# A change to a kernel

A Trainium2 kernel in raw Bass. Each change is traced through the code before it is run; then its result is given, and at the end why.

## The inputs

From the reference program:

~~~python
D_MODEL = 1024
BATCH = 1
SEQ = 512
DEPTH = 1
CHUNK = 64
D_MIX = D_MODEL
D_POOL = D_MIX // 2
D_LRU = D_MIX - D_POOL
POOL_WINDOWS = (2, 4, 8, 16)
POOL_GROUPS = len(POOL_WINDOWS)
POOL_GW = D_POOL // POOL_GROUPS
LRU_HEADS = 8
LRU_HD = D_LRU // LRU_HEADS
CONV_W = 4
LRU_C = 8.0
PEER_HEADS = 8
PEER_NKEYS = 128
PEER_N = PEER_NKEYS * PEER_NKEYS
PEER_DKEY = 256
PEER_TOPK = 16
PEER_BLOCK = 128
LN_EPS = 1e-5
ALPHA = (2.0 * DEPTH) ** 0.25
BETA = (8.0 * DEPTH) ** -0.25
kernel_name = "hybrid_pool_rglru_peer_deepnorm_adaln"
_drawn_inputs = setup_inputs
def setup_inputs(seed: int = 0) -> dict:
    key = jax.random.key(seed)
    ks = jax.random.split(key, 32)
    f32 = jnp.float32
    D = D_MODEL
    L = DEPTH
    def nrm(k, shape, s):
        return jax.random.normal(k, shape, f32) * s
    gate_slots = jnp.repeat(jnp.array([0.0, 0.0, 1.0, 0.0, 0.0, 1.0], f32), D)
    a_c = jax.random.uniform(ks[15], (L, D_LRU), f32, 0.9, 0.999)
    a0 = a_c ** (1.0 / LRU_C)
    return {
        "x": nrm(ks[0], (BATCH, SEQ, D), 1.0),
        "c": nrm(ks[1], (BATCH, D), 1.0),
        "ln0_g": 1.0 + nrm(ks[2], (D,), 0.02),
        "ln0_b": nrm(ks[3], (D,), 0.02),
        "ada_w": nrm(ks[4], (L, D, 6 * D), 0.2 * D ** -0.5),
        "ada_b": gate_slots + nrm(ks[5], (L, 6 * D), 0.02),
        "w_in": nrm(ks[6], (L, D, D_POOL + 2 * D_LRU), D ** -0.5),
        "pool_w": nrm(ks[7], (L, POOL_GROUPS, POOL_GW, POOL_GW), POOL_GW ** -0.5),
        "pool_scale": 1.0 + nrm(ks[8], (L, D_POOL), 0.02),
        "conv_w": nrm(ks[9], (L, CONV_W, 1, D_LRU), CONV_W ** -0.5),
        "conv_b": nrm(ks[10], (L, D_LRU), 0.02),
        "lru_wa": nrm(ks[11], (L, LRU_HEADS, LRU_HD, LRU_HD), LRU_HD ** -0.5),
        "lru_ba": nrm(ks[12], (L, LRU_HEADS, LRU_HD), 0.02),
        "lru_wx": nrm(ks[13], (L, LRU_HEADS, LRU_HD, LRU_HD), LRU_HD ** -0.5),
        "lru_bx": nrm(ks[14], (L, LRU_HEADS, LRU_HD), 0.02),
        "lru_lambda": jnp.log(a0) - jnp.log1p(-a0),
        "w_out": nrm(ks[16], (L, D_MIX, D), BETA * D_MIX ** -0.5),
        "ln1_g": 1.0 + nrm(ks[17], (L, D), 0.02),
        "ln1_b": nrm(ks[18], (L, D), 0.02),
        "peer_wq": nrm(ks[19], (L, D, PEER_HEADS * PEER_DKEY), D ** -0.5),
        "peer_k1": nrm(ks[20], (L, PEER_NKEYS, PEER_DKEY // 2), (PEER_DKEY // 2) ** -0.5),
        "peer_k2": nrm(ks[21], (L, PEER_NKEYS, PEER_DKEY // 2), (PEER_DKEY // 2) ** -0.5),
        "peer_u": nrm(ks[22], (L, PEER_N, D), D ** -0.5),
        "peer_v": nrm(ks[23], (L, PEER_N, D), BETA),
        "ln2_g": 1.0 + nrm(ks[24], (L, D), 0.02),
        "ln2_b": nrm(ks[25], (L, D), 0.02),
    }
def setup_inputs(seed=0):
    import zlib
    import numpy as np
    out = dict(_drawn_inputs(seed))
    spreads = {}
    factors = {'lru_ba': 19.445, 'lru_bx': 5.725, 'ln2_g': 8.167, 'ln2_b': 8.021, 'pool_scale': 2.791}
    for name, (base, spread) in spreads.items():
        noise = np.random.default_rng([zlib.crc32(name.encode()), seed]).standard_normal(out[name].shape)
        drawn = base * np.exp(spread * noise) if base else spread * noise
        out[name] = __import__('jax').numpy.asarray(drawn.astype(out[name].dtype))
    for name, factor in factors.items():
        out[name] = (out[name] * factor).astype(out[name].dtype)
    return out
~~~

## The kernel

This version passes the check below. Parts that the changes do not touch are left out, as marked.

~~~python
from contextlib import ExitStack
import concourse.bass as bass
from concourse import mybir
from concourse.alu_op_type import AluOpType as ALU
F32 = mybir.dt.float32
F32R = mybir.dt.float32r
F16 = mybir.dt.float16
U32 = mybir.dt.uint32
ACT = mybir.ActivationFunctionType
AX = mybir.AxisListType
P = 128
D = 1024
KD = D // P
S = 512
TB = S // P
NMOD = 6
WINDOWS = (2, 4, 8, 16)
NG = len(WINDOWS)
CONV_W = 4
H = 8
DK = 256
NK = 128
K = 16
PICKS = H * K
CHUNK_C = 512
PIECES = ([("ada", j) for j in range(4)] + [("win", 1), ("ada", 4), ("ada", 5), ("win", 0), ("ada", 6), ("ada", 7)]
          + [("win", 2), ("ada", 8), ("ada", 9), ("wout", 0), ("wout", 1), ("ada", 10)]
          + [("wq", 0), ("ada", 11), ("wq", 1), ("wq", 2), ("wq", 3)])
GATE_PIECES = (4, 5, 10, 11)
SLOTS = 4
SLOT_OF = [n % SLOTS for n in range(len(PIECES) - 5)] + [0, 3, 1, 2, 3]
CAND_A = 4 * K
CAND = CAND_A + (K - 4) * 4
LN_EPS = 1e-5
ALPHA = 2.0 ** 0.25
LRU_C = 8.0
DROPPED = -3.0e38
PAD_P = max(WINDOWS)
PAD_C = 4
NT = NK
# ... lines 41 to 50 stand in the diff
_n = 0
for _name, _w in (("c", 8), ("ada_b", 48), ("ln0_g", 8), ("ln0_b", 8), ("ln1_g", 8), ("ln1_b", 8),
                  ("pool_scale", 4), ("conv_b", 4), ("lru_ba", 4), ("lru_bx", 4), ("lam", 4),
                  ("conv_w", 16)):
    COLS[_name] = (_n, _n + _w)
    _n += _w
NCOLS = _n
ROWS = ("ln0_g", "ln0_b", "ln1_g", "ln1_b", "ln2_g", "ln2_b", "gate1_b", "gate2_b")
FIN_POOL = 3
BANKS_X = (2, 3, 4, 5)
BANKS_H = (4, 5, 0, 1)
NZ = 12
Y_BANKS = 6
BANKS_RANK = (7, 1)
BANKS_SCATTER = (7, 6)
AT_SCORES = (6, 12)
AT_EXP = 20
C_ID, C_IOTA, C_ONE, C_MEAN, C_EPS, C_CNT = 0, P, 2 * P, 3 * P, 3 * P + 1, 3 * P + 2
NCONST = C_CNT + NG * PAD_P
class Chain:
    def __init__(self, eng, sem, reg=None, per=0):
        self.eng, self.sem, self.reg, self.per, self.n = eng, sem, reg, per, 0
    def link(self, ins):
        ins.then_inc(self.sem, 1)
        self.n += 1
        self.eng.wait_ge(self.sem, self.n if self.reg is None else self.reg * self.per + self.n)
def build(nc, x, cols, rows, consts, ada_w, w_in, w_out, wq, pool_w, wa, wx, k1t, k2t, ut, v, out):
    ctx = ExitStack()
    with ctx:
# ... lines 80 to 83 left out
        gates = nc.dram_tensor("gates_dram", [NT // 2, P, NST, 2 * STAGE_T], F32, kind="Internal").ap()
        early = nc.dram_tensor("early_dram", [T_EARLY, P, S], F32, kind="Internal").ap()
# ... lines 86 to 100 left out
        hsum = sb("hsum", [P, H, KD])
        hmean = sb("hmean", [P, H, KD])
        h_hi = sb("h_hi", [P, KD, S], F32R)
        before = ExitStack()
        ARENA = 23552
        wbuf = before.enter_context(nc.sbuf_tensor("wbuf", [P, SLOTS * KD * CHUNK_C], F32))
        arena = before.enter_context(nc.sbuf_tensor("arena", [P, ARENA], F32))
        before.close()
        u_raw = sb("u_raw", [P, RT, KD, P])
        v_raw = sb("v_raw", [P, RT, D])
        early_in = sb("early_in", [P, RT, S])
        gate_in = sb("gate_in", [P, 2, NST, 2, STAGE_T])
# ... lines 113 to 116 left out
        u_hi, u_lo = (sb(n, [P, GT, KD, P], F32R) for n in ("u_hi", "u_lo"))
        h_lo = sb("h_lo", [P, KD, S], F32R)
        gelu_out = sb("gelu_out", [P, GT, S])
# ... lines 120 to 133 left out
        hT = wbuf[:, 3 * KD * CHUNK_C:].rearrange("p (k n) -> p k n", k=KD)
        piece_buf = wbuf[:, :].rearrange("p (s k n) -> p s k n", s=SLOTS, k=KD)
# ... lines 136 to 153 left out
        _, yT, gr, gi, wab, wxb = carve([(AFTER_Z,), (KD, S), (4, S), (4, S), (4, P), (4, P)])
# ... lines 155 to 160 left out
        stage_b, tail = carve([(NT, STAGE_T), (9 * P * TOK // 2 + S,)])
        stage = [wbuf[:, KD * CHUNK_C:3 * KD * CHUNK_C].rearrange("p (a b) -> p a b", a=NT), stage_b]
# ... lines 163 to 174 left out
        s_v = [sem(f"v_landed{n}") for n in range(RT)]
        s_g = [sem(f"gate_pair_landed{n}") for n in range(2)]
        s_early = [sem(f"early_landed{n}") for n in range(RT)]
# ... lines 178 to 199 left out
        s_hhi, s_hlo, s_uhi, s_ulo, s_vhi, s_vlo, s_whi, s_wlo, s_keyof = (
            sem(n) for n in ("h_hi_ready", "h_lo_ready", "u_hi_ready", "u_lo_ready", "v_hi_ready", "v_lo_ready",
                             "weighted_hi_ready", "weighted_lo_ready", "key_table_ready"))
        s_amm, s_act, s_w, s_vmm, s_acc, s_zacc, s_fsd, s_frs, s_fnorm, s_fing = (
# ... lines 204 to 236 left out
        def both_of(tables, at):
            return tables[:, :, bass.ds(at, TOK)].unsqueeze(2).to_broadcast([P, 2, P, TOK])
        def of(table, at):
            return table[:, bass.ds(at, TOK)].unsqueeze(1).to_broadcast([P, P, TOK])
        block = ctx.enter_context(nc.Block())
        @block.sync
        def _(sp):
            for tb in range(TB):
                sp.dma_start(xt[:, tb, :], x[tb * P:(tb + 1) * P, :]).then_inc(s_x[tb], 16)
            for n, (name, j) in enumerate(PIECES):
                slot = SLOT_OF[n]
                if (name, j) in (("win", 0), ("wq", 3)):
                    sp.wait_ge(s_hlo, KD if name == "win" else 2 * KD)
                if slot in SLOT_OF[:n]:
                    sp.wait_ge(*used_up(max(m for m in range(n) if SLOT_OF[m] == slot)))
                sp.dma_start(piece_buf[:, slot], src[name][j]).then_inc(s_piece[slot], 16)
            def load_u(i, c):
                tile = i * RT + (c + RT)
                sp.wait_ge(s_ulo, i * RT + (c + 1))
                sp.dma_start(u_raw[:, c % RT:c % RT + 1], ut[bass.ds(tile, 1)]
                             .rearrange("a p k n -> p a k n")).then_inc(s_u[c % RT], 16)
            def store_early(i, c):
                tile = i * RT + c
                sp.wait_ge(s_act, i * RT + (c + 1))
                sp.dma_start(early[bass.ds(tile, 1)].rearrange("a p n -> p a n"),
                             gelu_out[:, c % GT:c % GT + 1, :]).then_inc(s_spill[c % GT], 16)
            sp.wait_ge(s_wtlo, NZ + 4)
            for s in range(RT):
                sp.dma_start(u_raw[:, s], ut[s]).then_inc(s_u[s], 16)
            with sp.Fori(0, T_RANK // RT) as i:
                for s in range(RT):
                    load_u(i, s)
                    store_early(i, s)
            with sp.Fori(0, TB) as i:
                for s in range(RT):
                    load_u(i, T_RANK + s)
                    if s % 2:
                        block_of = i * 2 + s // 2
                        sp.wait_ge(s_scev, i * (P // 4) + (4 + (s // 2 + 1) * STAGE_T // 4))
                        sp.dma_start(gates[:, :, bass.ds(block_of, 1), :].rearrange("g p a n -> p g a n"),
                                     stage[s // 2].rearrange("p (g j a) t -> p g a (j t)", j=2, a=1)
                                     ).then_inc(s_stage[s // 2], 16)
                    store_early(i, T_RANK + s)
            sp.wait_ge(s_stage[0], 16 * (TB + 1))
            for s in range(2):
                sp.dma_start(v_raw[:, s, :], v[s]).then_inc(s_v[s], 16)
            for s in range(T_STORE):
                load_u(0, T_RANK + T_SCATTER + s)
                store_early(0, T_RANK + T_SCATTER + s)
                if s < RT:
                    sp.dma_start(early_in[:, s, :], early[s]).then_inc(s_early[s], 16)
                if s == RT - 1:
                    sp.wait_ge(s_stage[1], 16 * (TB + 1))
                    for g in range(2):
                        sp.dma_start(gate_in[:, g], gates[g].rearrange("p b (j t) -> p b j t", j=2)
                                     ).then_inc(s_g[g], 16)
            for s in range(2, RT):
# ... lines 294 to 323 stand in the diff
            sp.wait_ge(s_out, 16 * TB)
        @block.gpsimd
        def _(pool):
            def load_rows(g, b):
                for row, name in ((row_g, g), (row_b, b)):
                    r = ROWS.index(name)
                    pool.dma_start(row[:, :], rows[r:r + 1, :].to_broadcast([P, D])).then_inc(s_rows, 16)
            def load_gate_bias(name):
                r = ROWS.index(name)
                pool.dma_start(row_gate[:, :], rows[r:r + 1, :].to_broadcast([P, D])).then_inc(s_gatein, 16)
            for buf in (zp[:, :, 0:PAD_P], pa[:, :, 0:PAD_P], pb[:, :, 0:PAD_P], zx[:, :, 0:PAD_C], wab, wxb):
                pool.memset(buf, 0.0).then_inc(s_zero, 1)
            pool.wait_ge(s_zero, 6)
            for dst, w in ((wab, wa), (wxb, wx)):
                for o in range(2):
                    pool.dma_start(dst[64 * o:64 * o + 64, :, 64 * o:64 * o + 64],
                                   w[o::2].rearrange("c i j -> i c j")).then_inc(s_gatew, 16)
            pool.dma_start(pw, pool_w.rearrange("g i j -> i g j")).then_inc(s_gatew, 16)
            def affine(nth, n):
                if n == 0:
                    pool.wait_ge(s_tr, KD * (nth + 1))
                    pool.wait_ge(s_rows, 32 * (nth + 1))
                tb = n % TB
# ... lines 347 to 370 left out
            def centre(h):
                pool.wait_ge(s_hmean, h + 1)
                w = piece("wq", h // 2)[:, :, (h % 2) * DK:(h % 2 + 1) * DK]
                pool.tensor_tensor(w, w, hmean[:, h, :].unsqueeze(2).to_broadcast([P, KD, DK]), ALU.add
# ... lines 375 to 387 left out
            def split_u(i, c):
                pool.wait_ge(s_uhi, i * RT + (c + 1))
                pool.tensor_tensor(u_lo[:, c % GT], u_raw[:, c % RT], u_hi[:, c % GT].bitcast(F32), ALU.subtract
                                   ).then_inc(s_ulo, 1)
            def split_v(s, n):
                pool.wait_ge(s_vhi, n + 1)
                pool.tensor_tensor(v_lo[:, s, :], v_raw[:, s, :], v_hi[:, s, :].bitcast(F32), ALU.subtract
                                   ).then_inc(s_vlo, 1)
            split_u(0, 0)
            split_u(0, 1)
            pool.wait_ge(s_wtlo, NZ + 2 * H)
            pool.memset(acc[:, :, :], 0.0).then_inc(s_zacc, 1)
            for n in range(2 * TB):
                split_u(0, GT + n)
# ... lines 402 to 404 left out
            with pool.Fori(2 * TB // RT, T_RANK // RT - 1) as i:
                for s in range(RT):
                    split_u(i, GT + s)
            for n in range(T_RANK - RT, T_RANK - 1):
                split_u(0, GT + n)
            with pool.Fori(0, TB) as i:
                for step in range(2 * RT):
# ... lines 412 to 414 left out
                    if step % 2:
                        split_u(i, T_RANK + GT - 1 + step // 2)
            for n in range(T_EARLY - T_STORE - 1, T_EARLY):
                if n == T_EARLY - GT:
                    for s in range(GT):
                        split_v(s, s)
                split_u(0, GT + n)
            with pool.Fori(0, NT // RT - 1) as i:
                for c in range(GT, GT + RT):
                    split_v(c % RT, i * RT + c)
            for n in range(NT - GT, NT):
# ... lines 426 to 433 left out
        def _(act):
# ... lines 435 to 445 left out
            def modulate(nth, banks, scale, bias):
                act.wait_ge(s_sc, nth + 1)
                for k in range(KD):
                    act.wait_ge(s_tr, KD * nth + k + 1)
# ... lines 450 to 495 left out
            def queries(i, par, h, first):
                if not first:
# ... lines 498 to 508 left out
            def scores(par, h, first):
                act.wait_ge(s_smm, h + 1)
                if not first:
# ... lines 512 to 516 left out
            def hi_u(i, c):
                act.wait_ge(s_u[c % RT], i * 16 + 16 * (c // RT + 1))
                if c >= GT or not isinstance(i, int):
                    act.wait_ge(s_amm, i * RT + (c - (GT - 1)))
                act.activation(u_hi[:, c % GT], u_raw[:, c % RT], ACT.Copy).then_inc(s_uhi, 1)
            def early_gelu(i, c, banks):
                act.wait_ge(s_amm, i * RT + (c + 1))
                if c >= GT or not isinstance(i, int):
                    act.wait_ge(s_spill[c % GT], i * 32 + 16 * (c // GT))
                act.activation(gelu_out[:, c % GT, :], bank[banks[c % GT]][:, :], ACT.Gelu_apprx_tanh
                               ).then_inc(s_act, 1)
                hi_u(i, c + GT)
# ... lines 529 to 539 left out
            hi_u(0, 0)
            hi_u(0, 1)
# ... lines 542 to 550 left out
            rank_tiles(AT_EXP, T_TURN)
# ... lines 552 to 554 left out
                src_at = slice(0, S) if n < 2 else slice((n - 2) * S // 2, (n - 1) * S // 2)
                act.activation(dst, bank[n][:, src_at], ACT.Copy, scale=scale).then_inc(s_scev, 1)
            for n in range(T_TURN, T_RANK):
                early_gelu(0, n, BANKS_SCATTER)
            with act.Fori(0, TB) as i:
                for s in range(RT):
                    b = s // 2
                    if s % 2 == 0:
                        act.wait_ge(s_stage[b], i * 16 + 16)
                    for q in range(8):
                        act.wait_ge(s_scmm, i * (P // 4) + (4 + s * 8 + q + 1))
                        at = (s % 2) * 32 + 4 * q
                        dst = stage[b][:, :, at:at + 4].rearrange("p i t -> p t i")
                        act.activation(dst, bank[q % 4][:, :].rearrange("p (t i) -> p t i", t=4), ACT.Copy,
                                       scale=1.0 / GATE_UP).then_inc(s_scev, 1)
                    early_gelu(i, T_RANK + s, BANKS_SCATTER)
            def hi_v(s, landed, free):
                act.wait_ge(s_v[s], landed)
                if free is not None:
                    act.wait_ge(s_vmm, free)
                act.activation(v_hi[:, s, :], v_raw[:, s, :], ACT.Copy).then_inc(s_vhi, 1)
            for n in range(T_STORE):
                early_gelu(0, T_RANK + T_SCATTER + n, BANKS_SCATTER)
                if n == T_STORE - 3:
# ... lines 579 to 615 stand in the diff
                act.wait_ge(s_frs, tb + 1)
                act.activation(xt[:, tb, :], xt[:, tb, :], ACT.Identity, bias=nmean[:, tb:tb + 1],
                               scale=rstd[:, tb:tb + 1]).then_inc(s_fnorm, 1)
        @block.tensor
        def _(pe):
            def modulation(j):
                n = ada_order.index(j)
                pe.wait_ge(s_part, n + 1)
                if j in GATE_PIECES:
                    mm = pe.matmul(bank[(6, 3)[j % 2]][:, :], ones, part[:, n % 2, :], start=True, stop=True)
                else:
                    for m in range(4):
                        mm = pe.matmul(bank[7][:, 4 * j + m:4 * j + m + 1], part[:, n % 2, m * P:(m + 1) * P],
                                       ones[:, 0:1], start=True, stop=True)
                mm.then_inc(s_modmm, 1)
            def transposes(nth, banks, chunks=range(KD)):
                pe.wait_ge(s_ln, TB * (nth + 1))
                for k in chunks:
                    if k >= len(banks):
                        pe.wait_ge(s_h, KD * nth + k - len(banks) + 1)
                    for tb in range(TB):
                        mm = pe.transpose(bank[banks[k % len(banks)]][:, tb * P:(tb + 1) * P],
                                          xt[:, tb, k * P:(k + 1) * P], ident)
# ... lines 639 to 648 left out
            transposes(0, BANKS_X, range(4, KD))
            for n in range(12):
# ... lines 651 to 653 left out
                for k in range(KD):
                    if n == 0:
                        pe.wait_ge(s_hlo, k + 1)
                    mm = thrice(bank[n % 2][:, :], k, KD, ((u_hi[:, n % 2, k, :], u_lo[:, n % 2, k, :]),
# ... lines 658 to 682 left out
            def mixer_output(n, chunks):
                for k in chunks:
                    mm = pe.matmul(bank[n % Y_BANKS][:, :], yT[:, k, (n // 2) * P:(n // 2 + 1) * P],
                                   piece("wout", n % 2)[:, k, :], start=(k == 0), stop=(k == KD - 1))
# ... lines 687 to 690 left out
            for n in range(2 * TB):
                if n >= Y_BANKS:
                    pe.wait_ge(s_yres, n - Y_BANKS + 1)
                mixer_output(n, range(NG if n < Y_BANKS else 0, KD)).then_inc(s_ymm, 1)
# ... lines 695 to 698 left out
            def queries(par, h, first):
                for half in range(2):
                    pe.wait_ge(s_wtlo, NZ + 2 * h + half + 1)
                    if not first:
                        pe.wait_ge(s_qev, h * 2 + (half - 1))
                    for k in range(KD):
                        if first:
                            pe.wait_ge(s_hlo, KD + k + 1)
                        mm = thrice(bank[half][:, :], k, KD, ((u_hi[:, half, k, :], u_lo[:, half, k, :]),
                                                              (h_hi[:, k, :], h_lo[:, k, :])))
                    mm.then_inc(s_qmm, 1)
            def scores(par, h, first, var_at):
                pe.wait_ge(s_qev, h * 2 + 2)
                if not first:
# ... lines 713 to 725 left out
            pe.wait_ge(s_h, 2 * KD)
# ... lines 727 to 741 left out
            def expert_inputs(i, c, b, free, chunks=range(KD)):
                if 0 in chunks:
                    pe.wait_ge(s_ulo, i * RT + (c + 1))
                    if free is not None:
                        pe.wait_ge(s_act, free)
                for k in chunks:
                    mm = thrice(bank[b][:, :], k, KD, ((u_hi[:, c % GT, k, :], u_lo[:, c % GT, k, :]),
                                                       (h_hi[:, k, :], h_lo[:, k, :])))
                if KD - 1 in chunks:
                    mm.then_inc(s_amm, 1)
            pe.wait_ge(s_qev, 2 * H)
            for c in range(RT):
                if c == GT:
                    scores(1, H - 1, False, static_at(H - 1))
                expert_inputs(0, c, BANKS_RANK[c % GT], c - (GT - 1) if c >= GT else None)
            with pe.Fori(1, T_TURN // RT) as i:
                for c in range(RT):
                    expert_inputs(i, c, BANKS_RANK[c % GT], i * RT + (c - (GT - 1)))
            for c in range(T_TURN // RT * RT, T_TURN):
                expert_inputs(0, c, BANKS_RANK[c % GT], c - (GT - 1))
# ... lines 762 to 764 left out
            for n, (m, blocks) in enumerate(((e1, range(TB)), (e2, range(TB)), (wt, range(TB // 2)),
                                             (wt, range(TB // 2, TB)))):
                if n == 1:
                    pe.wait_ge(s_act, T_TURN)
# ... lines 769 to 777 left out
                    for t in range(4):
                        at, b = 4 * (q % 2) + t, q // 2
                        pe.matmul(bank[q][:, t * P:(t + 1) * P], onehot[b][:, 1, :, at], gate[b][:, 0, :, at],
                                  start=True, stop=False)
                        mm = pe.matmul(bank[q][:, t * P:(t + 1) * P], onehot[b][:, 1, :, at], gate[b][:, 1, :, at],
                                       start=False, stop=True)
                    mm.then_inc(s_scmm, 1)
            for c in range(T_TURN, T_RANK):
                expert_inputs(0, c, BANKS_SCATTER[c % GT], c - (GT - 1))
            with pe.Fori(0, TB) as i:
                for step in range(2 * RT):
                    scatter(i, step)
                    c = T_RANK + step // 2
                    expert_inputs(i, c, BANKS_SCATTER[c % GT], i * RT + (c - (GT - 1)),
                                  range((step % 2) * KD // 2, (step % 2 + 1) * KD // 2))
            for c in range(T_RANK + T_SCATTER, T_EARLY):
                expert_inputs(0, c, BANKS_SCATTER[c % GT], c - (GT - 1))
            def values(o, n, first, slots, j0=0, total=GT):
                t, d = slice(o // 2 * P, (o // 2 + 1) * P), slice(o % 2 * 512, (o % 2 + 1) * 512)
                if not first:
                    pe.wait_ge(s_acc, n - 3)
                for j, s in enumerate(slots, j0):
                    mm = thrice(bank[4 + o % 4][:, :], j, total, ((w_hi[:, s, t], w_lo[:, s, t]),
# ... lines 801 to 833 stand in the diff
                values(o, last + o, False, range(GT), 0, RT)
            pe.wait_ge(s_wlo, NT)
            pe.wait_ge(s_vlo, NT)
            for o in range(OUTS // 2):
                values(o, last + o, True, range(GT, RT), GT, RT)
            for o in range(OUTS // 2, OUTS):
                values(o, last + o, False, range(RT), 0, RT)
        @block.vector
        def _(ve):
            steps = Chain(ve, s_cv)
            link = steps.link
            def block_stats(tb):
                for b in range(2):
                    last = ve.bn_stats(st[:, tb, b, :], xt[:, tb, b * 512:(b + 1) * 512])
                link(last)
                ve.bn_aggr(mv[:, tb, :], st[:, tb, :, :]).then_inc(s_aggr, 1)
            def normalise(nth, tb):
                ve.wait_ge(s_sd, TB * nth + tb + 1)
                link(ve.reciprocal(rstd[:, tb:tb + 1], sd[:, tb:tb + 1]))
                ve.wait_ge(s_aggr, TB * nth + tb + 1)
                ve.tensor_scalar(xt[:, tb, :], xt[:, tb, :], mv[:, tb, 0:1], rstd[:, tb:tb + 1],
                                 ALU.subtract, ALU.mult).then_inc(s_ln, 1)
            def partial_modulation(j):
# ... lines 857 to 860 left out
                for k in range(KD):
# ... lines 862 to 868 left out
                    if k < KD - 1:
# ... lines 870 to 887 left out
            def low_input(nth, banks, scale, bias):
                ve.wait_ge(s_part, len(ada_order) if nth else 4)
                ve.wait_ge(s_sc, nth + 1)
                for k in range(KD):
                    ve.wait_ge(s_hhi, KD * nth + k + 1)
                    ve.tensor_scalar(hT[:, k, :], bank[banks[k % len(banks)]][:, :], scale[:, k:k + 1],
                                     bias[:, k:k + 1], ALU.mult, ALU.add).then_inc(s_h, 1)
                    ve.wait_ge(s_h, KD * nth + k + 1)
# ... lines 896 to 987 left out
            def head_means(i):
                for par in range(2):
                    w = piece_buf[:, bass.ds(i, 1), :, par * DK:(par + 1) * DK]
                    last = ve.tensor_reduce(hsum[:, bass.ds(i * 2 + par, 1), :], w, AX.X, ALU.add)
                return last
            def scaled_means(i):
                ve.tensor_scalar(hmean[:, bass.ds(i * 2, 1), :], hsum[:, bass.ds(i * 2, 1), :],
                                 -1.0 / DK, None, ALU.mult).then_inc(s_hmean, 1)
                ve.tensor_scalar(hmean[:, bass.ds(i * 2 + 1, 1), :], hsum[:, bass.ds(i * 2 + 1, 1), :],
# ... lines 997 to 1041 left out
            def route(par, h, chain):
# ... lines 1043 to 1060 left out
                ve.tensor_copy(vs[:, :, bass.ds(h * K, K)], c_val)
# ... lines 1062 to 1075 left out
                ve.tensor_reduce(e1[:, :, bass.ds(h * K, K)], ea, AX.X, ALU.add)
                ve.tensor_reduce(e2[:, :, bass.ds(h * K, K)], eb, AX.X, ALU.add).then_inc(s_e1e2, 1)
# ... lines 1078 to 1083 left out
            with ve.Fori(0, H // 2) as i:
# ... lines 1085 to 1100 left out
            link(ve.reciprocal(pk[:, 3, :], pk[:, 2, :]))
            ve.tensor_tensor(w4, v4, pk[:, 3, :].rearrange("p (t h) -> p t h", t=TB).unsqueeze(3).to_broadcast(full),
                             ALU.mult).then_inc(s_wt, 1)
            ve.wait_ge(s_scev, 4)
            for b in range(2):
                ve.sem_inc(s_stage[b], 16)
            ve.tensor_copy(wTh, wT).then_inc(s_keyof, 1)
            ve.wait_ge(s_keyof, 1)
            ve.tensor_tensor(wTl, wT, wTh, ALU.subtract).then_inc(s_keyof, 1)
            ve.wait_ge(s_keyof, 2)
            with ve.Fori(0, S // (2 * TOK)) as i:
                a, b = i * (2 * TOK), i * (2 * TOK) + TOK
                ve.wait_ge(s_scmm, i * 4 + 2)
                ve.tensor_tensor(onehot[0], key_of.unsqueeze(1).to_broadcast([P, 2, P, TOK]), both_of(iT, a),
                                 ALU.is_equal).then_inc(s_hot0, 1)
                ve.wait_ge(s_scmm, i * 4 + 4)
                ve.tensor_tensor(onehot[1][:, 0], key_of, of(i1T, b), ALU.is_equal).then_inc(s_hot1, 1)
                ve.wait_ge(s_hot0, i + 1)
                ve.tensor_tensor(gate[0], onehot[0][:, 0:1].to_broadcast([P, 2, P, TOK]), both_of(wThl, a),
                                 ALU.mult).then_inc(s_hot, 1)
                ve.tensor_tensor(onehot[1][:, 1], key_of, of(i2T, b), ALU.is_equal)
                ve.wait_ge(s_hot1, i + 1)
                ve.tensor_tensor(gate[1][:, 0], onehot[1][:, 0], of(wTh, b), ALU.mult).then_inc(s_hot, 1)
            def split_u(i, c):
# ... lines 1125 to 1139 stand in the diff
                if free is not None:
                    ve.wait_ge(s_vmm, free)
                ve.wait_ge(s_w, n + 1)
                ve.tensor_copy(w_hi[:, s, :], w_full[:, j, :]).then_inc(s_whi, 1)
                ve.wait_ge(s_whi, n + 1)
                ve.tensor_tensor(w_lo[:, s, :], w_full[:, j, :], w_hi[:, s, :].bitcast(F32), ALU.subtract
                                 ).then_inc(s_wlo, 1)
            def add_up(o, n):
# ... lines 1148 to 1181 stand in the diff
            ve.wait_ge(s_rows, 96)
            link = Chain(ve, s_cf).link
            for tb in range(TB):
                last = ve.tensor_tensor(acc[:, tb, :], acc[:, tb, :], row_gate[:, :], ALU.mult)
            link(last)
            for tb in range(TB):
# ... lines 1188 to 1195 stand in the diff
                link(ve.reciprocal(rstd[:, tb:tb + 1], sd[:, tb:tb + 1]))
                ve.scalar_tensor_tensor(out=nmean[:, tb:tb + 1], in0=mv[:, tb, 0:1], scalar=-1.0,
                                        in1=rstd[:, tb:tb + 1], op0=ALU.mult, op1=ALU.mult).then_inc(s_frs, 1)
            for tb in range(TB):
                for half in range(2):
                    o = 2 * tb + half
                    ve.wait_ge(s_vmm, last_sum + o + 1)
                    ve.tensor_tensor(w_full[:, half, :], bank[4 + o % 4][:, :], row_gate[:, half * 512:(half + 1) * 512],
                                     ALU.mult).then_inc(s_acc, 1)
                    piece_x = xt[:, tb, half * 512:(half + 1) * 512]
                    ve.wait_ge(s_acc, last_sum + o + 1)
                    link(ve.tensor_tensor(piece_x, piece_x, w_full[:, half, :], ALU.add))
                    last = ve.bn_stats(st[:, tb, half, :], piece_x)
                link(last)
                ve.bn_aggr(mv[:, tb, :], st[:, tb, :, :]).then_inc(s_ff, 1)
                if tb:
                    scale_and_bias(tb - 1)
            scale_and_bias(TB - 1)
            for tb in range(FIN_POOL, TB):
                ve.wait_ge(s_fnorm, tb + 1)
                link(ve.tensor_tensor(xt[:, tb, :], xt[:, tb, :], row_g[:, :], ALU.mult))
                ve.tensor_tensor(xt[:, tb, :], xt[:, tb, :], row_b[:, :], ALU.add).then_inc(s_fin[tb], 1)
STEPS_ROUTE = 13
def constants():
    import numpy as np
    a = np.zeros((P, NCONST), np.float32)
    a[:, C_ID:C_ID + P] = np.eye(P)
    a[:, C_IOTA:C_IOTA + P] = np.arange(P)
    a[:, C_ONE:C_ONE + P] = 1.0
    a[:, C_MEAN] = 1.0 / DK
    a[:, C_EPS] = LN_EPS
    for g, w in enumerate(WINDOWS):
        for t in range(PAD_P):
            a[:, C_CNT + g * PAD_P + t] = 1.0 / min(t + 1, w)
    return a
def kernel(x, c, ln0_g, ln0_b, ada_w, ada_b, w_in, pool_w, pool_scale, conv_w, conv_b,
           lru_wa, lru_ba, lru_wx, lru_bx, lru_lambda, w_out, ln1_g, ln1_b,
           peer_wq, peer_k1, peer_k2, peer_u, peer_v, ln2_g, ln2_b):
    import numpy as np
    import concourse.bacc as bacc
    from concourse.bass_utils import run_bass_kernel_spmd
    def chunks(a):
        return np.asarray(a).reshape(-1, P).T
    def pieces(w):
        w = np.asarray(w).reshape(KD, P, -1, CHUNK_C)
        return np.ascontiguousarray(w.transpose(2, 1, 0, 3))
    cols = np.concatenate([chunks(a) for a in (
        c, ada_b, ln0_g, ln0_b, ln1_g, ln1_b, pool_scale, conv_b, lru_ba, lru_bx, lru_lambda, conv_w)], axis=1)
    rows = np.stack([np.asarray(a).reshape(D) for a in (
        ln0_g, ln0_b, ln1_g, ln1_b, ln2_g, ln2_b, np.asarray(ada_b)[0, 2 * D:3 * D], np.asarray(ada_b)[0, 5 * D:])])
    arrays = {
        "x": np.asarray(x)[0], "cols": cols, "rows": rows, "consts": constants(),
# ... lines 1248 to 1254 stand in the diff
    nc = bacc.Bacc("TRN2", target_bir_lowering=False, num_devices=1)
    ins = {n: nc.dram_tensor(n + "_dram", a.shape, F32, kind="ExternalInput").ap() for n, a in arrays.items()}
    out = nc.dram_tensor("out_dram", (S, D), F32, kind="ExternalOutput").ap()
    build(nc, *(ins[n] for n in ("x", "cols", "rows", "consts", "ada_w", "w_in", "w_out", "wq", "pool_w",
                                 "wa", "wx", "k1t", "k2t", "ut", "v")), out)
    r = run_bass_kernel_spmd(nc, [{n + "_dram": a for n, a in arrays.items()}], core_ids=[0])
    return r.results[0]["out_dram"].reshape(1, S, D)
~~~

## The check

Each version is built for the chip and then run in the instruction-level simulator with its race detector on. The run must end, and the outputs must be finite and agree with the reference within bounds. A version can fail by a data race, a semaphore race, a deadlock, NaN or inf, wrong values, a read of memory that it has not written, or a refusal by the build. The simulator fills memory that was never written with NaN and refuses most reads of bytes that still belong to an earlier tile.

## Change 1, to the kernel above

~~~diff
--- before.py
+++ after.py
@@ -41,10 +41,12 @@
 GT = 2
 RT = 2 * GT
 OUTS = 2 * TB
+NGROUP = NT // GT
+LAST = NGROUP - GT
 TOK = 8
 STAGE_T = 64
 NST = S // STAGE_T
-T_TURN, T_RANK, T_SCATTER, T_STORE = 22, 24, 4 * TB, 8
+T_TURN, T_RANK, T_SCATTER, T_STORE = 22, 24, 4 * TB, 24
 T_EARLY = T_RANK + T_SCATTER + T_STORE
 GATE_UP = 2.0 ** 15
 COLS = {}
@@ -294,30 +296,43 @@
                 sp.dma_start(v_raw[:, s, :], v[s]).then_inc(s_v[s], 16)
             for s in range(GT):
                 sp.wait_ge(s_spill[s], 16 * T_EARLY // GT)
-            def load(i, with_u, with_early):
-                for s in range(RT):
-                    tile, pair = i * RT + (RT + s), i * 2 + (2 + s // 2)
-                    if with_u:
-                        load_u(i, s)
-                    sp.wait_ge(s_vlo, i * RT + (s + 1))
-                    sp.dma_start(v_raw[:, s:s + 1, :], v[bass.ds(tile, 1)].rearrange("a p n -> p a n")
-                                 ).then_inc(s_v[s], 16)
-                    if with_early or s % 2:
-                        sp.wait_ge(s_w, i * RT + (s + 1))
-                    if with_early:
-                        sp.dma_start(early_in[:, s:s + 1, :],
-                                     early[bass.ds(tile, 1)].rearrange("a p n -> p a n")
-                                     ).then_inc(s_early[s], 16)
-                    if s % 2:
-                        g = s // 2
-                        sp.dma_start(gate_in[:, g:g + 1].rearrange("p a b j t -> p a (b j t)"),
-                                     gates[bass.ds(pair, 1)].rearrange("a p b n -> p a (b n)")
-                                     ).then_inc(s_g[g], 16)
-            with sp.Fori(0, T_EARLY // RT - 1) as i:
-                load(i, False, True)
-            load(T_EARLY // RT - 1, False, False)
-            with sp.Fori(T_EARLY // RT, NT // RT - 1) as i:
-                load(i, True, False)
+            for s in range(GT + 1):
+                load_u(0, T_EARLY + s)
+            def load_group(i, r):
+                g = i * RT + r
+                if not isinstance(i, int) or T_EARLY + GT + 1 + g + RT < NT:
+                    load_u(i, T_EARLY + GT + 1 + r)
+                for j in range(GT):
+                    s = (GT * (r + 1) + j) % RT
+                    tile = i * (GT * RT) + (GT * (r + 1) + j)
+                    if not isinstance(i, int) or tile + RT < NT:
+                        sp.wait_ge(s_vlo, tile + 1)
+                        sp.dma_start(v_raw[:, s:s + 1, :], v[bass.ds(tile + RT, 1)].rearrange("a p n -> p a n")
+                                     ).then_inc(s_v[s], 16)
+                s, pair = (r + 1) % RT, i * RT + (r + 1)
+                if not isinstance(i, int) or pair + RT < NGROUP:
+                    sp.wait_ge(s_w, i * (GT * RT) + (GT * (r + 1) + 1))
+                    sp.dma_start(early_in[:, s:s + 1, :], early[bass.ds(pair + RT, 1)].rearrange("a p n -> p a n")
+                                 ).then_inc(s_early[s], 16)
+                if not isinstance(i, int) or pair + 2 < NGROUP:
+                    sp.wait_ge(s_w, i * (GT * RT) + (GT * (r + 1) + 2))
+                    sp.dma_start(gate_in[:, s % 2:s % 2 + 1].rearrange("p a b j t -> p a (b j t)"),
+                                 gates[bass.ds(pair + 2, 1)].rearrange("a p b n -> p a (b n)")
+                                 ).then_inc(s_g[s % 2], 16)
+            for s in range(GT):
+                sp.wait_ge(s_vlo, s + 1)
+                sp.dma_start(v_raw[:, s, :], v[RT + s]).then_inc(s_v[s], 16)
+            sp.wait_ge(s_w, 1)
+            sp.dma_start(early_in[:, 0, :], early[RT]).then_inc(s_early[0], 16)
+            sp.wait_ge(s_w, GT)
+            sp.dma_start(gate_in[:, 0], gates[2].rearrange("p b (j t) -> p b j t", j=2)).then_inc(s_g[0], 16)
+            for r in range(RT):
+                load_group(0, r)
+            with sp.Fori(1, NGROUP // RT - 2) as i:
+                for r in range(RT):
+                    load_group(i, r)
+            for g in range(NGROUP - 2 * RT, LAST):
+                load_group(g // RT, g % RT)
             for tb in range(TB):
                 sp.wait_ge(s_fin[tb], 1)
                 sp.dma_start(out[tb * P:(tb + 1) * P, :], xt[:, tb, :]).then_inc(s_out, 16)
@@ -579,37 +594,31 @@
                     act.wait_ge(s_stage[1], 16 * (TB + 1))
                     for j in range(GT):
                         hi_v(j, 16, None)
-            def gelu(i, c, first):
+            def gelu(i, c, stored, used):
                 act.wait_ge(s_amm, i * RT + (c + 1))
-                if first:
+                if stored:
                     act.wait_ge(s_spill[c % GT], 16 * T_EARLY // GT)
                 else:
-                    act.wait_ge(s_w, i * RT + (c - (GT - 1)))
+                    act.wait_ge(s_w, used)
                 act.activation(gelu_out[:, c % GT, :], bank[c % RT][:, :], ACT.Gelu_apprx_tanh).then_inc(s_act, 1)
-            def group(i, g2, first, with_inputs, ahead, last):
-                g = i * 2 + g2
-                if last:
-                    return
+            def group(i, r):
+                g = i * RT + r
                 for j in range(GT):
-                    c = (g2 + 1) * GT + j
-                    hi_v(c % RT, i * 16 + 16 * (c // RT + 1), None if first else g * OUTS)
-                for j in range(GT):
-                    c = (g2 + 1) * GT + j
-                    if with_inputs:
-                        gelu(i, c, isinstance(i, int) and i * RT + c < T_EARLY + GT)
-                    if with_inputs and ahead:
-                        hi_u(i, c + GT)
-            group(0, 0, True, False, False, False)
-            group(0, 1, False, False, False, False)
-            with act.Fori(1, T_EARLY // RT - 1) as i:
-                group(i, 0, False, False, False, False)
-                group(i, 1, False, False, False, False)
-            group(T_EARLY // RT - 1, 0, False, False, False, False)
-            group(T_EARLY // RT - 1, 1, False, True, True, False)
-            with act.Fori(T_EARLY // RT, NT // RT - 1) as i:
-                group(i, 0, False, True, True, False)
-                group(i, 1, False, True, True, False)
-            group(NT // RT - 1, 0, False, True, False, False)
+                    n = GT * (r + 1) + j
+                    first = isinstance(i, int) and g == 0
+                    hi_v(n % RT, i * (16 * GT) + 16 * (n // RT + 1), None if first else i * (RT * OUTS) + r * OUTS)
+                gelu(i, T_EARLY + 1 + r, isinstance(i, int) and g == 0, i * (GT * RT) + GT * r)
+                if not isinstance(i, int) or T_EARLY + GT + 1 + g < NT:
+                    hi_u(i, T_EARLY + GT + 1 + r)
+            gelu(0, T_EARLY, True, 0)
+            hi_u(0, T_EARLY + GT)
+            for r in range(RT):
+                group(0, r)
+            with act.Fori(1, NGROUP // RT - 2) as i:
+                for r in range(RT):
+                    group(i, r)
+            for g in range(NGROUP - 2 * RT, LAST + 1):
+                group(g // RT, g % RT)
             for tb in range(TB):
                 act.wait_ge(s_ff, tb + 1)
                 act.activation(sd[:, tb:tb + 1], mv[:, tb, 1:2], ACT.Sqrt, bias=eps).then_inc(s_fsd, 1)
@@ -801,33 +810,27 @@
                                                                        (v_hi[:, s, d], v_lo[:, s, d])))
                 if j == total - 1:
                     mm.then_inc(s_vmm, 1)
-            def group(i, g2, first, with_inputs):
-                g = i * 2 + g2
-                for j in range(GT):
-                    if with_inputs:
-                        c = (g2 + 1) * GT + j
-                        expert_inputs(i, c, c % RT, i * RT + (c - (RT - 1)))
-                    if j == 0:
-                        pe.wait_ge(s_wlo, g * GT + GT)
-                        pe.wait_ge(s_vlo, g * GT + GT)
-                    for o in range(j * OUTS // GT, (j + 1) * OUTS // GT):
-                        if first and o == 2:
-                            pe.wait_ge(s_act, T_EARLY)
-                        values(o, g * OUTS + o, first and o < 4, range(GT * g2, GT * g2 + GT))
-            group(0, 0, True, False)
-            group(0, 1, False, False)
-            with pe.Fori(1, T_EARLY // RT - 1) as i:
-                group(i, 0, False, False)
-                group(i, 1, False, False)
-            group(T_EARLY // RT - 1, 0, False, False)
+            def group(i, r):
+                c = T_EARLY + 1 + r
+                expert_inputs(i, c, c % RT, i * RT + (c - (RT - 1)))
+                pe.wait_ge(s_wlo, i * (GT * RT) + GT * (r + 1))
+                pe.wait_ge(s_vlo, i * (GT * RT) + GT * (r + 1))
+                for o in range(OUTS):
+                    first = isinstance(i, int) and i == 0 and r == 0 and o < 4
+                    values(o, i * (RT * OUTS) + (r * OUTS + o), first, range(r * GT % RT, r * GT % RT + GT))
             pe.wait_ge(s_scev, 4 + S // 4)
-            group(T_EARLY // RT - 1, 1, False, True)
-            with pe.Fori(T_EARLY // RT, NT // RT - 1) as i:
-                group(i, 0, False, True)
-                group(i, 1, False, True)
-            for c in range(GT, RT):
-                expert_inputs(NT // RT - 1, c, c, NT - RT + (c - (RT - 1)))
-            last = (NT // GT - 2) * OUTS
+            expert_inputs(0, T_EARLY, T_EARLY % RT, T_EARLY - (RT - 1))
+            pe.wait_ge(s_act, T_EARLY)
+            for r in range(RT):
+                group(0, r)
+            with pe.Fori(1, NGROUP // RT - 2) as i:
+                for r in range(RT):
+                    group(i, r)
+            for g in range(NGROUP - 2 * RT, LAST):
+                group(g // RT, g % RT)
+            c = NT - 1
+            expert_inputs(0, c, c % RT, c - (RT - 1))
+            last = LAST * OUTS
             pe.wait_ge(s_wlo, NT - GT)
             pe.wait_ge(s_vlo, NT - GT)
             for o in range(OUTS // 2):
@@ -1125,15 +1128,15 @@
                 ve.wait_ge(s_uhi, i * RT + (c + 1))
                 ve.tensor_tensor(u_lo[:, c % GT], u_raw[:, c % RT], u_hi[:, c % GT].bitcast(F32), ALU.subtract
                                  ).then_inc(s_ulo, 1)
-            def weigh(i, c, is_early, free):
-                s, j, n = c % RT, c % GT, i * RT + c
-                if is_early:
-                    ve.wait_ge(s_early[s], i * 16 + 16 * (c // RT + 1))
+            def weigh(i, c, free):
+                s, j, n = c % RT, c % GT, i * (GT * RT) + c
+                if j == 0:
+                    ve.wait_ge(s_early[c // GT % RT], i * 16 + 16 * (c // (GT * RT) + 1))
                 else:
-                    ve.wait_ge(s_act, n + 1)
+                    ve.wait_ge(s_act, i * RT + (T_EARLY + c // GT + 1))
                 g = c // GT
-                ve.wait_ge(s_g[g % 2], i * 16 + 16 * (g // 2 + 1))
-                made = (early_in[:, s, :] if is_early else gelu_out[:, j, :])
+                ve.wait_ge(s_g[g % 2], i * 32 + 16 * (g // 2 + 1))
+                made = (early_in[:, g % RT, :] if j == 0 else gelu_out[:, g % GT, :])
                 ve.tensor_tensor(w_full[:, j, :].rearrange("p (b t) -> p b t", b=NST),
                                  made.rearrange("p (b t) -> p b t", b=NST), gate_in[:, g % 2, :, j, :], ALU.mult
                                  ).then_inc(s_w, 1)
@@ -1148,34 +1151,31 @@
                 ve.wait_ge(s_vmm, n + 1)
                 part = acc[:, o // 2, (o % 2) * 512:(o % 2 + 1) * 512]
                 ve.tensor_tensor(part, part, bank[4 + o % 4][:, :], ALU.add).then_inc(s_acc, 1)
-            def group(i, g2, first, is_early, ahead, last):
-                g = i * 2 + g2
+            def group(i, r):
+                g = i * RT + r
+                first = isinstance(i, int) and g == 0
+                for j in range(GT):
+                    weigh(i, GT * (r + 1) + j, None if first else i * (RT * OUTS) + r * OUTS)
+                if not isinstance(i, int) or T_EARLY + GT + 1 + g < NT:
+                    split_u(i, T_EARLY + GT + 1 + r)
                 if not first:
-                    ve.wait_ge(s_acc, g * OUTS)
-                for j in range(GT):
-                    if not last:
-                        c = (g2 + 1) * GT + j
-                        weigh(i, c, is_early, None if first else g * OUTS)
-                        if ahead:
-                            split_u(i, c + GT)
-                    for o in range(j * OUTS // GT, (j + 1) * OUTS // GT):
-                        add_up(o, g * OUTS + o)
+                    ve.wait_ge(s_acc, i * (RT * OUTS) + r * OUTS)
+                for o in range(OUTS):
+                    add_up(o, i * (RT * OUTS) + (r * OUTS + o))
             ve.wait_ge(s_scmm, 4 + S // 4)
-            for j in range(GT):
-                weigh(0, j, True, None)
+            weigh(0, 0, None)
+            weigh(0, 1, None)
             ve.wait_ge(s_zacc, 1)
             ve.wait_ge(s_ulo, T_EARLY + GT)
-            group(0, 0, True, True, False, False)
-            group(0, 1, False, True, False, False)
-            with ve.Fori(1, T_EARLY // RT - 1) as i:
-                group(i, 0, False, True, False, False)
-                group(i, 1, False, True, False, False)
-            group(T_EARLY // RT - 1, 0, False, True, False, False)
-            group(T_EARLY // RT - 1, 1, False, False, True, False)
-            with ve.Fori(T_EARLY // RT, NT // RT - 1) as i:
-                group(i, 0, False, False, True, False)
-                group(i, 1, False, False, True, False)
-            last_sum = (NT // GT - 2) * OUTS
+            split_u(0, T_EARLY + GT)
+            for r in range(RT):
+                group(0, r)
+            with ve.Fori(1, NGROUP // RT - 2) as i:
+                for r in range(RT):
+                    group(i, r)
+            for g in range(NGROUP - 2 * RT, LAST):
+                group(g // RT, g % RT)
+            last_sum = LAST * OUTS
             ve.wait_ge(s_acc, last_sum)
             ve.wait_ge(s_rowg, 4)
             ve.wait_ge(s_x0, 2 * TB)
@@ -1188,8 +1188,8 @@
                 last = ve.scalar_tensor_tensor(out=xt[:, tb, :], in0=xt[:, tb, :], scalar=ALPHA, in1=acc[:, tb, :],
                                                op0=ALU.mult, op1=ALU.add)
             link(last)
-            for c in range(GT, RT):
-                weigh(NT // RT - 1, c, False, last_sum)
+            for n in range(NT - GT, NT):
+                weigh(0, n, last_sum)
             ve.wait_ge(s_wlo, NT)
             def scale_and_bias(tb):
                 ve.wait_ge(s_fsd, tb + 1)
@@ -1248,7 +1248,7 @@
         "ada_w": pieces(ada_w), "w_in": pieces(w_in), "w_out": pieces(w_out), "wq": pieces(peer_wq),
         "pool_w": np.asarray(pool_w)[0], "wa": np.asarray(lru_wa)[0], "wx": np.asarray(lru_wx)[0],
         "k1t": np.asarray(peer_k1)[0].T, "k2t": np.asarray(peer_k2)[0].T,
-        "ut": np.asarray(peer_u)[0].reshape(NT, P, KD, P).transpose(0, 3, 2, 1),
+        "ut": np.asarray(peer_u)[0].reshape(NGROUP, GT, P, KD, P).transpose(1, 0, 4, 3, 2).reshape(NT, P, KD, P),
         "v": np.asarray(peer_v)[0].reshape(NT, P, D),
     }
     arrays = {n: np.ascontiguousarray(a) for n, a in arrays.items()}
~~~

### Trace

1. The diff in order.
 - Constants: NGROUP = 64, LAST = 62; T_STORE 8→24, so T_EARLY = 24+16+24 = 64. `early` grows in DRAM.
 - SP tail: `u_raw`, `v_raw`, `early_in`, `gate_in` reloads with s_ulo, s_vlo, s_w, s_u, s_v, s_early, s_g.
 - Act tail: `v_hi`, `gelu_out`, `u_hi`, banks 0–3.
 - PE tail: one expert tile and eight `values` per group.
 - Vector tail: `weigh` takes `early_in` for j=0 and `gelu_out` for j=1; `split_u` and `add_up` move.
 - Host: `ut` is permuted.

2. Does the permutation match what `weigh` multiplies? `reshape(NGROUP, GT, P, KD, P).transpose(1, 0, 4, 3, 2)` puts tile 2g+j at j*64+g, with the inner axes (last P, KD, expert) as before. Stored tiles 0..63 are therefore the even tiles, and 64+g is the odd tile of group g. `weigh` reads slot g%4 of `early_in` for j=0 and `gelu_out[g % GT]` for j=1. Tile 64+g sits in slot (64+g)%2 = g%2. `v` and `gates` keep their order. The pairing holds.

3. Store phase with T_STORE = 24. SP `load_u(0, 40+s)` reaches c=63, which loads tile 67. `store_early` reaches tile 63. Each s_spill gets 32 stores, and 16*64//2 = 512 agrees. Pool's loop is range(39, 64), splitting c = 41..65, so s_ulo ends at 66. Act reaches `early_gelu(0, 63)`, hence `hi_u(0, 65)`. At n=21 act finishes `hi_u(0, 63)` and then does hi_v 0 and 1; pool does split c=63, then split_v 0 and 1, then c=64. No circular wait there. The first four early reads are of tiles whose spill act's later gelus have already waited for.

4. Who increments s_ulo after 66? Vector waits `s_ulo, T_EARLY + GT` = 66 before `split_u(0, 66)`, so pool's increments are finished before Vector's begin. One count cannot be met by either engine.

5. Start of the tail: can it lock? SP issues loads of tiles 68 and 69 at s_ulo 65 and 66 (pool), then waits 67 for tile 70. Vector reaches 67 after weigh 0 and weigh 1. Weigh 0 needs s_early[0]≥16 and s_g[0]≥16, both issued earlier. Weigh 1 needs s_act≥65: act's `gelu(0, 64)` needs s_amm 65, and PE's tile 64 needs s_ulo 65 and s_act 61. `hi_u(0, 66)` needs s_u[2] ≥ 272; tile 66 is the 17th load of slot 2, already issued by `load_u(0, 62)`. Everything needed precedes SP's wait at 67.

6. PSUM at that point. Tile 64 uses bank 0, after `pe.wait_ge(s_scev, 4 + S // 4)`, so act has emptied the scatter outputs. Early tiles 62 and 63 used banks 7 and 6; `values` writes banks 4–7 only after s_act≥64. Tiles 65, 66, 67 take banks 1, 2, 3. Tile 68 returns to bank 0 with `c - (RT - 1)` = 65, the gelu of tile 64. The Trainium skill says two engines in one bank collide; these waits keep them apart. For `values`, `s_acc >= n-3` frees the bank four outputs back.

7. Steady state, group g.
 - PE runs tile 65+g, needing s_ulo 66+g, provided by Vector's group g−2 (or the prologue).
 - Act does hi_v of group g+1 after s_vmm 8g, gelu of 65+g, and hi_u of 67+g after s_amm 66+g.
 - Vector weighs group g+1 (s_act 66+g), splits 67+g, and adds group g.
 - PE's values g needs s_wlo 2(g+1), from Vector's group g−1.
 Each wait points at an earlier or already-issued item. At g=20 (i=5, r=0): tile 85, s_wlo 42, vmm 160, gelu needs s_w 40. All match groups 0..19 being complete.

8. Is `gelu_out` overwritten too soon? Tile 65+g replaces tile 63+g, whose consumer is the second weigh of group g−1, giving s_w = 2g. `used` is i*8+2r = 2g. At g=0 the previous occupant is stored tile 63, covered by s_spill[1] 512; tile 64 replaces 62 under s_spill[0] 512. Closed.

9. SP reload indices. v: `tile+RT` into the same slot after s_vlo tile+1; pool's subtraction follows act's copy, so both readers are done. g=0 loads 6 and 7, after the prologue's 4 and 5; g=60 loads 126 and 127. Early: pair=g+1, s_w≥2·pair+1, loading early[pair+4]; g=58 loads 63. Gates: s_w≥2·pair+2, loading pair+2; g=60 loads 63. u: tile 71+g; g=56 loads 127 and later groups skip. The dynamic loop covers g=4..55, reaching u 126, early 60, gates 58. All are in bounds.

10. Do landed counts match? For r=3, c=8: slot 8//2%4 = 0, count i*16+32; group 4 (i=0) is the second load of early slot 0. Gate: i*32+16*(4//2+1) = 48 for i=0; gates 0, 2, 4 in slot 0 make three. Final group 63: s_early[3] 256 (16 loads), s_g[1] 512 (32 loads), s_act 128. Each next load on one of these landed semaphores waits on a consumer that saw the previous count of 16, so the DMA sharing hazard the Trainium skill describes does not arise there.

11. Does SP starve a consumer? Vector's group g needs gates g+1 from `load_group(g-2)`, early g+1 from g−4 and v g+1 from g−2. `load_group(g)` waits only on things Vector's group g, pool and act reach before needing SP's later loads. It closes.

12. End. PE groups 0..61 run tiles 65..126, then tile 127 in bank 3 with s_act 124. Act goes to g=62, giving gelu 127 and v_hi 126, 127 with vmm 480+16 = 496. hi_u and split_u stop at g=60 (tile 127). last = last_sum = 496. Group 62 uses slots 0, 1 and group 63 slots 2, 3, as the final `values` calls expect. The last weighs wait s_vmm 496 before overwriting w slots 2, 3 of group 61.

13. Vector read-after-write. `weigh` waits its own s_w n+1 and s_whi n+1, with n = i*8+c counting every weigh. `add_up` now follows `s_acc >= 8g`, so the accumulator's prior sums are landed. `w_full[:, j]` is next rewritten two weighs later, after its w_lo read was issued on the same FIFO queue, with waits in between.

14. SBUF does not grow, and operands keep their engines. The riskiest new access is act's gelu into `gelu_out` over an odd tile not yet weighed, closed by `act.wait_ge(s_w, used)` with used = 2g. No fault was found, so the forecast is a pass. The remaining doubt lies in left-out lines and in the larger loop bodies.

Verdict before the run: it passes the check (chance of passing: 89 in 100).

### Result

The version passed the check. It also gave the right result on a Trainium2 chip.

## Why change 1 passed

A near version deadlocked:

~~~text
DeadlockException: Deadlock detected!
simulate(): machine quiescent with 41 timeline(s) still parked — deadlock:
  core 0 I-1021: parked on SemWait { wait: SyncWait { sync_type: semaphore, id: 185, ant_name: Some("v_hi_ready"), wait_mode: sem_ge_reg, wait_value: None, wait_reg: Some("Pool_tmp_1018") }, receive_overhead_ns: 35 }
  core 0 I-1850: parked on SemWait { wait: SyncWait { sync_type: semaphore, id: 112, ant_name: Some("v_landed0"), wait_mode: sem_ge_imm, wait_value: Some(32), wait_reg: None }, receive_overhead_ns: 4 }
[cut]
~~~

From that version to this one:

~~~diff
--- before.py
+++ after.py
@@ -320,4 +320,7 @@
                                  gates[bass.ds(pair + 2, 1)].rearrange("a p b n -> p a (b n)")
                                  ).then_inc(s_g[s % 2], 16)
+            for s in range(GT):
+                sp.wait_ge(s_vlo, s + 1)
+                sp.dma_start(v_raw[:, s, :], v[RT + s]).then_inc(s_v[s], 16)
             sp.wait_ge(s_w, 1)
             sp.dma_start(early_in[:, 0, :], early[RT]).then_inc(s_early[0], 16)
~~~

The easiest break is the refill of `v_raw` slots 0 and 1 with tiles 4 and 5. The store phase loads only `v[0]` to `v[3]`. `load_group(0, 0)` starts at tile 2: it waits for s_vlo 3 and 4 and loads `v[6]` and `v[7]` into slots 2 and 3. The next call, `load_group(0, 1)`, waits for s_ulo 69 in `load_u`, then for s_vlo 5, and only then loads `v[8]`. Tiles 4 and 5 therefore come only from `sp.dma_start(v_raw[:, s, :], v[RT + s]).then_inc(s_v[s], 16)`, under `sp.wait_ge(s_vlo, s + 1)`.

The near version lacks those three lines. In act's `group(0, 1)`, `hi_v` takes n = 4, slot 0, landed 16*(4//4+1) = 32: the printed wait of `v_landed0` for 32. Only 16 ever arrives. The other printed wait, on `v_hi_ready` by a Pool register, is likely `split_v(0, 4)`, which needs s_vhi 5. Act, parked there, never runs the gelu of tile 66, so Vector's second weigh of group 2 waits for s_act 67 and never reaches the split that makes s_ulo 69. SP then likely stops at its wait for s_ulo 69, ahead of s_vlo 5; that entry is cut from the message. Each waits on another, and nobody loads tile 4.

The rule comes from the code: every count waited for needs an increment issued ahead of the waits that depend on it. The near version on a chip: not run.

The trace in hindsight. The forecast was right. Step 9 decided it in passing: "g=0 loads 6 and 7, after the prologue's 4 and 5". It did not say that no other load brings those tiles.

Step 11 holds as written: "Vector's group g needs gates g+1 from `load_group(g-2)`, early g+1 from g−4 and v g+1 from g−2". The need for v g+1 comes through act, whose `group` does `hi_v` of group g+1 before the gelu that Vector's second weigh in group g waits for. The step did not add that for g=1 those tiles come from the prologue, in the lines that the near version lacks.

The result settles the doubt in step 14 about left-out lines and the larger loop bodies.

To carry over. When a reload loop is changed to start at a later group, list which statement loads each buffer slot for the first few groups, and check that each load is issued before the waits that depend on its data.
